# A change to a kernel

A Trainium2 kernel in raw Bass for eight cores. Each change is traced through the code before it is run; then its result is given, and at the end why.

## The inputs

From the reference program:

~~~python
D_MODEL = 1024
BATCH = 1
SEQ = 1024
DEPTH = 1
ATT_HEAD_DIM = 64
ATT_HEADS_PER_GROUP = 8
ATT_GROUPS = ((128, 1), (512, 4), (2048, 16))
ATT_N_HEADS = ATT_HEADS_PER_GROUP * len(ATT_GROUPS)
ATT_WIDTH = ATT_N_HEADS * ATT_HEAD_DIM
ATT_OUT_WIDTH = ATT_HEADS_PER_GROUP * ATT_HEAD_DIM
ATT_BLOCK = 128
ROPE_THETA = 500000.0
ROPE_DIM = ATT_HEAD_DIM // 4
HGRN_EXPAND = 128
HGRN_HEADS = D_MODEL // HGRN_EXPAND
HGRN_KEY_DIM = HGRN_EXPAND
HGRN_VAL_DIM = D_MODEL // HGRN_HEADS
HGRN_WIDTH = HGRN_HEADS * HGRN_KEY_DIM
HGRN_V_WIDTH = HGRN_HEADS * HGRN_VAL_DIM
HGRN_CHUNK = 64
N_BRANCH = 2
MIX_IN_WIDTH = 3 * ATT_WIDTH + 2 * HGRN_WIDTH + 2 * HGRN_V_WIDTH + N_BRANCH * D_MODEL
D_FF = 2816
PLE_DIM = 256
ALPHA = (2 * DEPTH) ** 0.25
BETA = (8 * DEPTH) ** -0.25
LN_EPS = 1e-5
RMS_EPS = 1e-6
kernel_name = "hybrid_dilated_attn_hgrn2_macaron_deepnorm"
_drawn_inputs = setup_inputs
def setup_inputs(seed: int = 0) -> dict:
    key = jax.random.key(seed)
    ks = jax.random.split(key, 24)
    f32 = jnp.float32
    def nrm(k, shape, scale):
        return jax.random.normal(k, shape, f32) * scale
    def gain(k, shape):
        return 1.0 + 0.05 * jax.random.normal(k, shape, f32)
    def bias(k, shape):
        return 0.02 * jax.random.normal(k, shape, f32)
    x = jax.random.normal(ks[0], (BATCH, SEQ, D_MODEL), f32)
    p = jax.random.normal(ks[1], (DEPTH, BATCH, SEQ, PLE_DIM), f32)
    start = jax.random.randint(ks[2], (BATCH, 1), 0, 4096, dtype=jnp.int32)
    positions = start + jnp.arange(SEQ, dtype=jnp.int32)[None, :]
    return {
        "x": x,
        "p": p,
        "positions": positions,
        "ffn1_w_in": nrm(ks[3], (DEPTH, D_MODEL, 2 * D_FF), D_MODEL ** -0.5),
        "ffn1_w_out": nrm(ks[4], (DEPTH, D_FF, D_MODEL), BETA * D_FF ** -0.5),
        "ln1_g": gain(ks[5], (DEPTH, D_MODEL)),
        "ln1_b": bias(ks[6], (DEPTH, D_MODEL)),
        "w_mix_in": nrm(ks[7], (DEPTH, D_MODEL, MIX_IN_WIDTH), D_MODEL ** -0.5),
        "hgrn_lb_logits": nrm(ks[8], (DEPTH + 1, HGRN_WIDTH), 0.5),
        "hgrn_norm_g": gain(ks[9], (DEPTH, HGRN_V_WIDTH)),
        "w_proj_attn": nrm(ks[10], (DEPTH, ATT_OUT_WIDTH, D_MODEL), ATT_OUT_WIDTH ** -0.5),
        "w_proj_hgrn": nrm(ks[11], (DEPTH, HGRN_V_WIDTH, D_MODEL), HGRN_V_WIDTH ** -0.5),
        "w_mix_out": nrm(ks[12], (DEPTH, D_MODEL, D_MODEL), BETA * D_MODEL ** -0.5),
        "ln2_g": gain(ks[13], (DEPTH, D_MODEL)),
        "ln2_b": bias(ks[14], (DEPTH, D_MODEL)),
        "ffn2_w_in": nrm(ks[15], (DEPTH, D_MODEL, 2 * D_FF), D_MODEL ** -0.5),
        "ffn2_w_out": nrm(ks[16], (DEPTH, D_FF, D_MODEL), BETA * D_FF ** -0.5),
        "ln3_g": gain(ks[17], (DEPTH, D_MODEL)),
        "ln3_b": bias(ks[18], (DEPTH, D_MODEL)),
        "ple_w_proj": nrm(ks[19], (DEPTH, PLE_DIM, D_MODEL), BETA * PLE_DIM ** -0.5),
        "ple_w_gate": nrm(ks[20], (DEPTH, D_MODEL, D_MODEL), D_MODEL ** -0.5),
    }
def setup_inputs(seed=0):
    import zlib
    import numpy as np
    out = dict(_drawn_inputs(seed))
    spreads = {}
    factors = {'hgrn_lb_logits': 6.108, 'hgrn_norm_g': 7.347, 'ln2_b': 2.962, 'ln3_b': 3.028}
    for name, (base, spread) in spreads.items():
        noise = np.random.default_rng([zlib.crc32(name.encode()), seed]).standard_normal(out[name].shape)
        drawn = base * np.exp(spread * noise) if base else spread * noise
        out[name] = __import__('jax').numpy.asarray(drawn.astype(out[name].dtype))
    for name, factor in factors.items():
        out[name] = (out[name] * factor).astype(out[name].dtype)
    return out
~~~

## The kernel

This version passes the check below. Parts that the changes do not touch are left out, as marked.

~~~python
import math
import numpy as np
import concourse.bass as bass
from concourse import mybir
from contextlib import ExitStack
F32 = mybir.dt.float32
F32R = mybir.dt.float32r
I32 = mybir.dt.int32
ACT = mybir.ActivationFunctionType
ALU = mybir.AluOpType
CORES = 8
P = 128
SEQ = 1024
# ... lines 14 to 16 left out
HALF = 512
KT = DM // P
TT = SEQ // P
D_FF = 2816
FT = D_FF // P
FFN_STEPS = FT // 2
# ... lines 23 to 39 left out
RAW_SLOTS = 4
# ... lines 41 to 43 left out
K2 = FT // 2
# ... lines 45 to 47 left out
RAW_BEFORE = 2 * FT // RAW_SLOTS
MORE_OUT = 3
RAW_RING = RAW_SLOTS + MORE_OUT
# ... lines 51 to 58 left out
class Weights:
    def __init__(self, nc, ctx, dram):
        self.dram = dram
        self.raw = ctx.enter_context(nc.sbuf_tensor("w_raw", [P, RAW_SLOTS, DM], F32))
# ... lines 63 to 67 left out
        self.raw_ready = [ctx.enter_context(nc.semaphore(f"w_raw_ready{s}")) for s in range(RAW_SLOTS)]
        self.hi_ready = ctx.enter_context(nc.semaphore("w_hi_ready"))
        self.ready = ctx.enter_context(nc.semaphore("w_ready"))
        self.used = ctx.enter_context(nc.semaphore("w_used"))
    def raw_place(self, u):
        at = u - FIRST_UNIT
        if u >= ATT_BASE:
            s = u % RAW_SLOTS
            loads = RAW_BEFORE + ring_loads((s - RAW_FIRST) % RAW_SLOTS, len(STEPS)) + (u - ATT_BASE) // RAW_SLOTS + 1
        elif at % RAW_RING < RAW_SLOTS:
            s, loads = (RAW_FIRST + at % RAW_RING) % RAW_SLOTS, RAW_BEFORE + ring_loads(at % RAW_RING, at + 1)
        else:
            s, loads = at % RAW_RING - RAW_SLOTS, EARLY_USES + ring_loads(at % RAW_RING, at + 1)
            return self.out_raw[:, s, :], self.out_raw_ready[s], loads
        return self.raw[:, s, :], self.raw_ready[s], loads
    def load(self, sp, base, j, given=None):
# ... lines 84 to 90 left out
    def load_step(self, sp, at, cols, src):
        place, arrived, _ = self.raw_place(FIRST_UNIT + at)
        sp.dma_start(place[:, cols], src).then_inc(arrived, 16)
# ... lines 94 to 112 left out
    def wait(self, pe, base, j):
        pe.wait_ge(self.ready, base + j - FIRST_UNIT + 1 + RAW_SLOTS)
# ... lines 115 to 128 left out
        def sb(n, shape, dt=F32):
            return ctx.enter_context(nc.sbuf_tensor(f"{name}_{n}", shape, dt))
# ... lines 131 to 234 left out
MIXED_FROM, MIXED = 74, 3
STEPS = [("out", n) for n in range(MIXED_FROM)]
for n in range(MIXED):
    STEPS += [("fill", n), ("out", MIXED_FROM + n)]
assert MIXED_FROM + MIXED == OUT_UNITS
STEPS += [("fill", n) for n in range(MIXED, FILL_UNITS)]
STEP_AT = {what: at for at, what in enumerate(STEPS)}
(P1, P6, P5, P2, P7, P3, P4) = range(7)
PRODUCT_ORDER = (P1, P6, P2, P5, P3, P7, P4)
PRODUCT_BANK = {P1: 0, P6: 4, P2: 0, P5: 4, P3: 4, P7: 0, P4: 0}
READ_BEFORE = {j: max((x for x in range(j) if PRODUCT_BANK[PRODUCT_ORDER[x]] == PRODUCT_BANK[PRODUCT_ORDER[j]]), default=None) for j in range(7)}
def step_loads(at):
    what, n = STEPS[at]
    if what == "fill":
        return 1
    return 1 + (PRODUCT_ORDER[n // K2] not in (P5, P7)) + (RAW_SLOTS <= n < K2)
def ring_loads(place, before):
    return sum(step_loads(at) for at in range(before) if at % RAW_RING == place)
T1_BEHIND = 8
# ... lines 254 to 260 stand in the diff
READ_AT = {25: 1, 36: 2, 45: 3, 57: 4, 67: 5, LAST_STEP + 3: 6}
COPY_AT = K2 + 4
ADD_AT = {**{38 + t: ("U", t, 1) for t in range(4)}, **{49 + t: ("V", 4 + t, 1) for t in range(4)}, **{53 + t: ("U", 4 + t, 0) for t in range(4)}}
ADDS = [ADD_AT[at] for at in sorted(ADD_AT)]
STATISTICS = {58: ((0, (0, 1)), (1, (0, 1))), 59: ((2, (0, 1)), (3, (0, 1))), 71: ((4, (1,)), (5, (1,))), 72: ((6, (1,)), (7, (1,))),
              LAST_STEP + 3: ((4, (0,)), (5, (0,))), LAST_STEP + 4: ((6, (0,)), (7, (0,)))}
MOMENTS = {59: (0,), LAST_STEP + 4: (1, 2)}
DEVIATIONS = {61: (0,), LAST_STEP + 7: (1, 2)}
SCALES = {62: (0,), LAST_STEP + 5: (1, 2)}
ROWS = {63: 0, 64: 1, 65: 2, 66: 3, LAST_STEP + 8: 4, LAST_STEP + 9: 5, LAST_STEP + 10: 6}
TURNED_AT = {0: (65, 66, 66, 67, 68, 68, 69, 70), 1: (88, 88, 89, 89, 90, 90, 91, 91), 2: KT * (len(STEPS) - 1,)}
TURNS_AT = {at: [KT * group + k for k, x in enumerate(steps) if x == at] for group, steps in TURNED_AT.items() for at in steps}
SPREAD_AT = {min(at + AHEAD, len(STEPS) + EARLY - 1): parts for at, parts in TURNS_AT.items()}
FILL_KEPT = {min(STEP_AT["fill", 4 * b + 3] + 4, len(STEPS) + EARLY - 1): b for b in range(len(FILL_BLOCKS))}
WARM_START, WARM_NORM = 14, (10, 11)
# ... lines 276 to 279 left out
LAST_PAIR = FT - 1
# ... lines 281 to 283 left out
EARLY_TOKENS = {(0, 0): P1, (1, 0): P2, (0, 1): X12_FORM, (1, 1): P3}
EARLY_BLOCKS = [(p, row, part) for part in range(2) for p in range(EARLY_PAIRS) for row in range(2)]
EARLY_PRODUCTS = [(p, row, part, half) for half in range(2) for p, row, part in EARLY_BLOCKS]
LATER = [(p, j) for p in range(EARLY_PAIRS, FT) for j in range(FORMS)]
EARLY_AT = {what: n + 1 for n, what in enumerate(EARLY_PRODUCTS)}
PRODUCT_AT = {what: len(EARLY_PRODUCTS) + n + 1 for n, what in enumerate(LATER)}
PRODUCT_AT.update({(p, EARLY_FORM[row, part]): EARLY_AT[p, row, part, 1] for p, row, part in EARLY_BLOCKS})
PRODUCT_AT.update({(1, j): EARLY_AT[1, 1, 0, 1] for j in (P1, P7, P3)})
PRODUCTS = len(EARLY_PRODUCTS) + len(LATER)
FORM_AT = {(p, EARLY_FORM[row, part]): n + 1 for n, (p, row, part) in enumerate(EARLY_BLOCKS)}
FORM_AT.update({what: len(EARLY_BLOCKS) + n + 1 for n, what in enumerate(LATER)})
X_ORDER = (P1, P2, X12_FORM, P3, P5, P6, P7, P4)
FIRST_PIECES = KT // 2
X_PIECES = {j: FIRST_PIECES if j == P1 else 2 for j in X_ORDER}
X_AT = {what: n + 1 for n, what in enumerate((j, h) for j in X_ORDER for h in range(X_PIECES[j]))}
# ... lines 299 to 305 stand in the diff
    f = p // 2 + K2 * (p % 2)
    return 6 * (f // 2) + 2 * (f % 2) + kind
def out_unit(f):
    return 6 * (f // 2) + 4 + f % 2
def ffn_block(nc, K, name):
    W, ps, hT_hi, hT_lo, ident = K.W, K.ps, K.hT_hi, K.hT_lo, K.ident
    with ExitStack() as ctx:
        def sb(n, shape, dt=F32):
            return ctx.enter_context(nc.sbuf_tensor(f"{name}_{n}", shape, dt))
        def at(n, shape, place, dt=F32):
            return nc.alloc_sbuf_tensor_at(f"{name}_{n}", shape, dt, offset=place)
        def sem(n):
            return ctx.enter_context(nc.semaphore(f"{name}_{n}"))
        acc = K.acc
# ... lines 320 to 326 stand in the diff
        odd_raw = at("odd_raw", [P, FORMS, HALF], arena + ODD_BYTES)
        tiles8 = at("tiles", [P, 8, HALF], arena + 2 * ODD_BYTES)
        even_hi, even_lo = (w[:, :, :].rearrange("p s (h n) -> p (s h) n", n=HALF) for w in (W.hi, W.lo))
        even_raw = at("even_raw", [P, FORMS, HALF], W.lo_place)
        spare = [at(f"spare{x}", [P, HALF], place + FORMS * HALF * F32_BYTES)[:, :] for x, place in enumerate((W.hi_place, W.lo_place))]
        first_sum, p5_sum = (spare[0], tiles8[:, 0, :]), (spare[1], tiles8[:, 1, :])
        u_sum, p7_sum, silu_left, silu_right, g_left, g_right = (tiles8[:, n, :] for n in range(2, 8))
        def x_form(n, place):
            size = KT // 2 * HALF * F32_BYTES
            return at(f"{n}_hi", [P, KT // 2, HALF], place, F32R), at(f"{n}_lo", [P, KT // 2, HALF], place + size, F32R)
        x_size = KT * HALF * F32_BYTES
        T1, T2, T3 = (x_form(n, place) for n, place in (("t1", K.acc_place + x_size), ("t2", K.acc_place), ("t3", K.own_place)))
        top, bottom, left, right = slice(0, KT // 2), slice(KT // 2, KT), slice(0, HALF), slice(HALF, SEQ)
        def quarter(rows, cols):
            return hT_hi[:, rows, cols], hT_lo[:, rows, cols]
        XF = {P1: quarter(top, right), P2: quarter(bottom, right), P3: quarter(top, left), P4: quarter(bottom, left),
              P5: T1, P6: T2, P7: T3}
        hi_raw, lo_raw = at("hi_raw", [P, KT, SEQ], K.h_place), at("lo_raw", [P, KT, SEQ], K.h_place + KT * SEQ * F32_BYTES)
# ... lines 345 to 348 left out
        X21 = lo_raw[:, bottom, left]
        T_raw = hi_raw[:, bottom, left]
# ... lines 351 to 368 left out
        g_hi, g_lo = hT_hi[:, :, right], hT_lo[:, :, right]
        def g_raw(n):
            return W.raw_place(FIRST_UNIT + STEP_AT["out", n])[0][:, right]
# ... lines 372 to 377 left out
        def w_in(p, kind):
            return W.raw_ready[2 * ((p + 1) % 2) + kind]
        def a_block(p, j):
            return {P1: w_raw(p, 0)[:, left], P2: w_raw(p, 0)[:, right], P4: w_raw(p, 1)[:, right]}[j]
        def early_block(p, row, part):
            return w_raw(p, row)[:, (left, right)[part]]
        def early_bank(p, row, half):
            return bank(p, ((P1, P5), (P6, P7))[row][half])
        def bank(p, j):
            return ps[4 * (p % 2) + FORM_BANK[j]][:, :]
        zeros = tiles8[:, 7, 0:P]
        s_tile, s_first = at("s_tile", [P, HALF], K.own_place + x_size)[:, :], (tiles8[:, 0, :], tiles8[:, 1, :])
        acc_tiles = at("acc_tiles", [P, 8, HALF], K.acc_place + TT // 2 * DM * F32_BYTES)
        def weight_sum(kind, x):
            if kind == "T1":
                return hi_raw[:, x, left] if x < KT else (hi_raw[:, 4, right], lo_raw[:, 4, right], lo_raw[:, 5, right])[x - KT]
            if kind == "T3":
                return lo_raw[:, x, left] if x < KT else (lo_raw[:, 6, right], lo_raw[:, 7, right], rest[:, 0, :])[x - KT]
            return acc_tiles[:, x, :] if x < KT else hi_raw[:, 5 + x - KT, right]
        tok_high, tok_ready, x_sum, x_diff = sem("tok_high"), sem("tok_ready"), sem("x_sum"), sem("x_diff")
        x_in = [sem(f"x_in{n}") for n in range(4)]
        gated_out, t_made, t_out = sem("gated_out"), sem("t_made"), sem("t_out")
        s_made, gated_in, s4_out, t_in, added = x_sum, x_in[1], x_in[0], x_in[2:4], x_diff
        S_MADE, GATED_IN, S4_OUT, T_IN, ADDED = 6, 16, 32, 16, 3
        left_in = [[K.ring_ready[2 * p + row] for row in range(2)] for p in range(EARLY_PAIRS)]
        first_in = [x_in[0], x_in[1], K.ring_ready[4], K.ring_ready[5]]
        sum_made, w_high, w_ready, product_done = sem("sum_made"), sem("w_high"), sem("w_ready"), sem("product_done")
        first_kept, p5_kept, p7_kept, left_silu, right_silu = (sem(n) for n in ("first_kept", "p5_kept", "p7_kept", "left_silu", "right_silu"))
        combined = sem("combined")
        right_step, g_left_made = sem("right_step"), sem("g_left_made")
        right_stored, left_stored = sem("right_stored"), sem("left_stored")
        acc_ready, res_ready, out_free, fill_free = (sem(n) for n in ("acc_ready", "res_ready", "out_free", "fill_free"))
        L = LayerNorm(nc, ctx, K, name, 0, y)
        K.fill_free, K.y_ready, K.low_ready = fill_free, L.y_ready, L.low_ready
        side = RopeTables(nc, ctx, K, positions)
# ... lines 413 to 417 left out
        def c21_made(p):
            return p + 3 if p < EARLY_PAIRS else 3 * p + 1
# ... lines 420 to 425 left out
        def g_right_made(p):
            return 3 * (p - EARLY_PAIRS) + 3
        def kept(p):
            return p - EARLY_PAIRS + 1
# ... lines 430 to 436 left out
        def rows_of(n):
            kind, x = PRODUCT_ORDER[n // K2], n % K2
            if kind in (P1, P2, P4):
                return K.g_rows[2 * x + (kind != P1), :, right if kind == P4 else left]
            return K.s_rows[(P5, P6, P7, P3).index(kind), x, :, :]
        def weights_of(n):
# ... lines 443 to 445 left out
            return W.dram[out_unit(x if kind == P1 else x + K2), :, left if kind in (P1, P2) else right]
        def sum_of(at):
            what, n = STEPS[at] if at < len(STEPS) else ("attention", 0)
            kind = {P6: "T2", P5: "T1", P7: "T3"}.get(PRODUCT_ORDER[n // K2]) if what == "out" else None
            return None if kind is None else (kind, n % K2)
        def width_at(at):
            return HALF if at < len(STEPS) and STEPS[at][0] == "out" else DM
        def s_count(x, n):
            return S_MADE + 4 * x + n
        @block.sync
        def _(sp):
# ... lines 457 to 468 left out
            def store_right(p):
                sp.dma_start(K.g_rows[p, :, right], g_right).then_inc(right_stored, 16)
            def store_left(p):
                sp.dma_start(K.g_rows[p, :, left], g_left).then_inc(left_stored, 16)
            def store(p):
                sp.wait_ge(right_step, g_right_made(p))
                store_right(p)
                sp.wait_ge(g_left_made, kept(p))
                store_left(p)
            def store_s(kind, x, src, done):
                sp.dma_start(K.s_rows[(P5, P6, P7, P3).index(kind), x, :, :], src).then_inc(done, 16)
            def store_first_sums():
                for n, (kind, src) in enumerate(((P5, s_first[1]), (P7, s_first[0]), (P6, s_tile))):
                    sp.wait_ge(s_made, s_count(0, n + 1))
                    store_s(kind, 0, src, gated_out)
                sp.wait_ge(s_made, s_count(0, 4))
                store_s(P3, 0, g_left, s4_out)
# ... lines 486 to 494 stand in the diff
                sp.wait_ge(right_stored, 16 * (2 * x + 1))
                sp.dma_start(s_tile, K.g_rows[2 * x, :, right]).then_inc(gated_in, 16)
            def store_s1(x):
                sp.wait_ge(s_made, s_count(x, 4))
                store_s(P5, x, s_tile, gated_out)
            def store_sums(p):
# ... lines 501 to 507 stand in the diff
                if at >= RAW_RING:
                    sp.wait_ge(W.ready, at - RAW_RING + 1 + RAW_SLOTS)
# ... lines 510 to 515 stand in the diff
                if n == 6 * K2:
                    sp.wait_ge(t_out, 16 * K2)
                if PRODUCT_ORDER[n // K2] not in (P5, P7):
                    W.load_step(sp, at, left, weights_of(n))
# ... lines 520 to 526 stand in the diff
                    sp.dma_start(weight_sum("T3", n), W.dram[out_unit(n), :, right]).then_inc(W.raw_place(FIRST_UNIT + at)[1], 16)
            def load_blocks(x):
                if x >= 2:
                    sp.wait_ge(t_in[x % 2], T_IN + 32 * (x // 2))
                for kind, cols in (("T1", left), ("T3", right)):
                    sp.dma_start(weight_sum(kind, x), W.dram[out_unit(x), :, cols]).then_inc(t_in[x % 2], 16)
            def store_t4(x):
                sp.wait_ge(t_made, SUM_AT["T4", x])
                sp.dma_start(K.t_rows[x, :, :], weight_sum("T4", x)).then_inc(t_out, 16)
            def load_half(p, row, part):
                src = W.dram[in_unit(p, row), :, (left, right)[part]]
                sp.dma_start(early_block(p, row, part), src).then_inc((left_in[p][row], w_in(p, row))[part], 16)
            load_half(0, 0, 0)
            for k in (1, 3):
                sp.dma_start(X11[:, k, :], K.xT_dram[k, :, left]).then_inc(first_in[k], 16)
            for p, row in ((0, 1), (1, 0), (1, 1)):
                load_half(p, row, 0)
            sp.dma_start(X21, K.xT_dram[bottom, :, left].rearrange("k p n -> p k n")).then_inc(x_in[2], 16)
# ... lines 545 to 547 left out
            sp.dma_start(X12[:, :, :], K.xT_dram[top, :, right].rearrange("k p n -> p k n")).then_inc(x_in[3], 16)
            sp.wait_ge(x_in[0], 16)
            sp.dma_start(X22[:, :, :], K.xT_dram[bottom, :, right].rearrange("k p n -> p k n")).then_inc(x_in[0], 16)
            sp.dma_start(ident[:, :], K.ident_dram).then_inc(K.const_ready, 16)
            L.loads(sp)
            for p in range(EARLY_PAIRS):
                next_w(p + 2)
                sp.wait_ge(combined, u_made(p))
                store_left(p)
            for p in range(EARLY_PAIRS):
                sp.wait_ge(combined, c21_made(p))
                store_right(p)
            sp.wait_ge(product_done, EARLY_AT[1, 1, 0, 1])
            sp.wait_ge(left_stored, 16)
            sp.wait_ge(right_stored, 16)
            for tile, cols in ((s_first[0], left), (s_tile, right)):
                sp.dma_start(tile, K.g_rows[0, :, cols]).then_inc(gated_in, 16)
            for p in range(2 * EARLY_PAIRS, FT):
                next_w(p)
                if p - 3 >= EARLY_PAIRS:
                    store(p - 3)
                    store_sums(p - 3)
                else:
                    store_first_sums()
            for n in range(2):
                for j in (P1, P2, P4):
                    sp.wait_ge(w_ready, FORM_AT[LAST_PAIR - 1, j])
                sp.wait_ge(sum_made, sums_made(LAST_PAIR))
                load_step(n)
            store(LAST_PAIR - 2)
            store_sums(LAST_PAIR - 2)
            for n in range(2, 4):
                for j in (P1, P2, P4):
                    sp.wait_ge(w_ready, FORM_AT[LAST_PAIR, j])
                sp.wait_ge(sum_made, sums_made(FT))
# ... lines 583 to 601 stand in the diff
                if 0 <= at - T4_OUT < K2:
                    store_t4(at - T4_OUT)
            for j in range(EARLY + RAW_SLOTS):
                W.load(sp, ATT_BASE, j)
        @block.scalar
        def _(act):
            def hi(p, j):
                if j in SUM_OF:
                    act.wait_ge(sum_made, sums_made(p) + SUM_OF[j])
                    src = w_sum(p, j)
                else:
                    act.wait_ge(w_in(p, int(j == P4)), 16 * (p // 2 + 1))
                    src = a_block(p, j)
                made(act, p - 2, j)
                act.activation(w_form(p, j)[0], src, ACT.Copy).then_inc(w_high, 1)
# ... lines 617 to 623 left out
            def early_silu(p, half):
                act.wait_ge(product_done, EARLY_AT[p, 0, 1, half])
                if p:
                    act.wait_ge(combined, (u_made, c21_made)[half](p - 1))
# ... lines 628 to 634 left out
            def keep_first(p):
                made(act, p, P1)
                if p == EARLY_PAIRS + 1:
                    act.wait_ge(gated_out, 48)
                if p - 2 >= EARLY_PAIRS:
                    act.wait_ge(combined, u_made(p - 2))
                act.activation(first_sum[p % 2], bank(p, P1), ACT.Copy).then_inc(first_kept, 1)
            def keep_p5(p):
                made(act, p, P5)
                if p - 2 >= EARLY_PAIRS:
                    act.wait_ge(right_step, p57_made(p - 2))
                act.activation(p5_sum[p % 2], bank(p, P5), ACT.Copy).then_inc(p5_kept, 1)
            def keep_p7(p):
                made(act, p, P7)
                if p > EARLY_PAIRS:
                    act.wait_ge(right_step, p57_made(p - 1))
                act.activation(p7_sum, bank(p, P7), ACT.Copy).then_inc(p7_kept, 1)
            def silu_c11(p):
                made(act, p, P2)
                if p > EARLY_PAIRS:
                    act.wait_ge(g_left_made, kept(p - 1))
                else:
                    act.wait_ge(combined, u_made(p - 1))
                act.activation(silu_left, bank(p, P2), ACT.Silu).then_inc(left_silu, 1)
            def silu_c12(p):
                act.wait_ge(combined, c12_made(p))
                act.activation(silu_right, silu_right, ACT.Silu).then_inc(right_silu, 1)
            def g_to_hi(n):
                W.arrived(act, FIRST_UNIT + STEP_AT["out", n])
                if n < G_SLOTS:
                    made(act, LAST_PAIR, P1)
# ... lines 666 to 668 left out
            for k in (0, 2):
                act.dma_start(X11[:, k, :], K.xT_dram[k, :, left]).then_inc(first_in[k], 16)
# ... lines 671 to 704 left out
            for p in range(2, LAST_PAIR):
# ... lines 706 to 717 left out
            p = LAST_PAIR
# ... lines 719 to 723 left out
            keep_p5(p)
            W.split_hi(act, FIRST_UNIT, 3, HALF)
            g_to_hi(0)
            silu_c11(p)
            for n in range(1, 4):
                g_to_hi(n)
            keep_p7(p)
            silu_c12(p)
            for at in range(4, len(STEPS) + EARLY):
                if sum_of(at) is None:
                    W.split_hi(act, FIRST_UNIT, at, width_at(at))
                else:
                    act.wait_ge(t_made, SUM_AT[sum_of(at)])
                    W.split_hi(act, FIRST_UNIT, at, HALF, weight_sum(*sum_of(at)))
# ... lines 738 to 743 stand in the diff
                        else:
                            act.wait_ge(product_done, PRODUCTS + t + 1)
                        act.activation(u_sums[:, t, :], ps[PRODUCT_BANK[P1] + t][:, :], ACT.Copy).then_inc(out_free, 1)
                if at in X_AGAIN:
                    t = X_AGAIN.index(at)
                    if t == 0:
                        made(act, LAST_PAIR, P6)
                    if t == TT // 2:
                        act.wait_ge(t_out, 16 * K2)
                    act.dma_start(acc[:, t, :], K.x_dram[:, t, :]).then_inc(acc_ready, 16)
                if at == SIDE_SCALAR_AT:
                    side.scalar(act)
                for group in DEVIATIONS.get(at, ()):
                    L.deviations(act, group)
# ... lines 758 to 769 left out
        def _(pool):
            def sums(p):
# ... lines 772 to 776 left out
                pool.tensor_tensor(s1, u[:, left], u[:, right], ALU.add).then_inc(sum_made, 1)
                made(pool, p - 2, P6)
                pool.wait_ge(sum_made, sums_made(p) + 1)
                pool.tensor_tensor(s2, s1, a[:, left], ALU.subtract).then_inc(sum_made, 1)
                made(pool, p - 2, P7)
                pool.tensor_tensor(s3, a[:, left], u[:, left], ALU.subtract).then_inc(sum_made, 1)
                made(pool, p - 2, P3)
                pool.wait_ge(sum_made, sums_made(p) + 2)
                pool.tensor_tensor(s4, a[:, right], s2, ALU.subtract).then_inc(sum_made, 1)
            def right_half(p):
                pool.wait_ge(p5_kept, kept(p))
                pool.wait_ge(p7_kept, kept(p))
                pool.wait_ge(right_stored, 16 * p)
                pool.wait_ge(s_made, s_count(p // 2, p % 2))
                pool.tensor_tensor(g_right, p5_sum[p % 2], p7_sum, ALU.add).then_inc(right_step, 1)
                pool.wait_ge(right_step, p57_made(p))
                pool.wait_ge(combined, u_made(p))
                pool.tensor_tensor(g_right, g_right, u_sum, ALU.add).then_inc(right_step, 1)
                pool.wait_ge(right_step, c22_made(p))
                pool.wait_ge(right_silu, p + 1)
                pool.tensor_tensor(g_right, g_right, silu_right, ALU.mult).then_inc(right_step, 1)
            def left_half(p):
                pool.wait_ge(combined, c21_made(p))
                pool.wait_ge(left_silu, p + 1)
                pool.tensor_tensor(g_left, g_left, silu_left, ALU.mult).then_inc(g_left_made, 1)
# ... lines 802 to 808 left out
            for p in range(EARLY_PAIRS, FT):
                if p < LAST_PAIR:
# ... lines 811 to 819 left out
        def _(dve):
# ... lines 821 to 833 left out
            def early_gated(p, half):
                dve.wait_ge(product_done, EARLY_AT[p, 1, 1, half])
                dve.wait_ge((left_silu, right_silu)[half], p + 1)
                if p:
                    dve.wait_ge((left_stored, right_stored)[half], 16 * p)
                dve.tensor_tensor((g_left, g_right)[half], early_bank(p, 1, half), (silu_left, silu_right)[half], ALU.mult).then_inc(combined, 1)
# ... lines 840 to 850 left out
            def u_of(p):
                made(dve, p, P6)
                dve.wait_ge(first_kept, kept(p))
                if p > EARLY_PAIRS:
                    dve.wait_ge(right_step, c22_made(p - 1))
                    dve.wait_ge(combined, c21_made(p - 1))
                dve.tensor_tensor(u_sum, bank(p, P6), first_sum[p % 2], ALU.add).then_inc(combined, 1)
            def c12(p):
                made(dve, p, P3)
                dve.wait_ge(combined, u_made(p))
                if p > EARLY_PAIRS:
                    dve.wait_ge(right_step, g_right_made(p - 1))
                else:
                    dve.wait_ge(combined, c21_made(p - 1))
                dve.tensor_tensor(silu_right, bank(p, P3), u_sum, ALU.add).then_inc(combined, 1)
            def c21(p):
                made(dve, p, P4)
                dve.wait_ge(left_stored, 16 * p)
                if p % 2:
                    dve.wait_ge(s_made, s_count(p // 2, 1))
                else:
                    dve.wait_ge(s4_out, S4_OUT + 16 * (p // 2))
                dve.tensor_tensor(g_left, bank(p, P4), u_sum, ALU.add).then_inc(combined, 1)
            def first_sums():
                s3, s1 = s_first
                dve.wait_ge(product_done, EARLY_AT[1, 1, 0, 1])
                dve.wait_ge(combined, c21_made(EARLY_PAIRS - 1))
                dve.wait_ge(gated_in, GATED_IN + 32)
                dve.tensor_tensor(s1, s_tile, g_right, ALU.add).then_inc(s_made, 1)
                dve.tensor_tensor(s3, s3, s_tile, ALU.subtract).then_inc(s_made, 1)
                dve.wait_ge(s_made, s_count(0, 2))
                dve.tensor_tensor(s_tile, g_right, s3, ALU.subtract).then_inc(s_made, 1)
                dve.wait_ge(left_stored, 32)
                dve.wait_ge(s_made, s_count(0, 3))
                dve.tensor_tensor(g_left, g_left, s_tile, ALU.subtract).then_inc(s_made, 1)
            def s3_of(x):
                dve.wait_ge(right_step, g_right_made(2 * x))
# ... lines 888 to 898 stand in the diff
                dve.tensor_tensor(g_left, g_left, s_tile, ALU.subtract).then_inc(s_made, 1)
            def s1_of(x):
                dve.wait_ge(gated_in, GATED_IN + 32 + 16 * x)
                dve.tensor_tensor(s_tile, s_tile, g_right, ALU.add).then_inc(s_made, 1)
            def g_to_lo(n):
                dve.wait_ge(tok_high, X_SPLITS + n + 1)
                dve.tensor_tensor(g_lo[g_place(n)], g_raw(n), g_hi[g_place(n)].bitcast(F32), ALU.subtract).then_inc(tok_ready, 1)
            def weights_sum(kind, x):
                tile = weight_sum(kind, x)
                if kind == "T1" and x < RAW_SLOTS:
                    dve.wait_ge(t_in[x % 2], T_IN + 32 * (x // 2 + 1))
                    ins = dve.tensor_tensor(tile, weight_sum("T3", x), tile, ALU.subtract)
                elif kind == "T1":
                    W.arrived(dve, FIRST_UNIT + x)
                    ins = dve.tensor_tensor(tile, weight_sum("T3", x), W.raw_place(FIRST_UNIT + x)[0][:, left], ALU.subtract)
                elif kind == "T4":
                    u = FIRST_UNIT + STEP_AT["out", 2 * K2 + x]
                    W.arrived(dve, u)
                    ins = dve.tensor_tensor(tile, W.raw_place(u)[0][:, 0:HALF], tile, ALU.subtract)
                else:
                    u = FIRST_UNIT + STEP_AT["out", K2 + x]
                    W.arrived(dve, u)
                    dve.wait_ge(t_made, SUM_AT["T1", x])
                    ins = dve.tensor_tensor(tile, W.raw_place(u)[0][:, 0:HALF], weight_sum("T1" if kind == "T2" else "T3", x), ALU.subtract)
                ins.then_inc(t_made, 1)
            def read(j):
                kind = PRODUCT_ORDER[j]
                for t in range(4):
# ... lines 927 to 930 left out
                    sums, u, v = ps[PRODUCT_BANK[kind] + t][:, :], u_sums[:, t, :], v_sums[:, t, :]
# ... lines 932 to 946 left out
            def add(what, row, c):
# ... lines 948 to 950 left out
                dve.scalar_tensor_tensor(a, (u_sums if what == "U" else v_sums)[:, row % 4, :], 0.5, a, ALU.mult, ALU.add).then_inc(added, 1)
            dve.sem_inc(W.ready, RAW_SLOTS)
# ... lines 953 to 974 left out
                lo(2, j)
            early_gated(0, 1)
            x_lo(P7)
            lo(2, P2)
            x_lo(P4)
            early_gated(1, 1)
            for j in (P7, P3, P4):
                lo(2, j)
            for p in range(2, LAST_PAIR):
                lo(p + 1, P1)
                lo(p + 1, P6)
                u_of(p)
                if p == EARLY_PAIRS:
                    first_sums()
# ... lines 989 to 995 stand in the diff
                    s1_of(p // 2 - 1)
                for j in (P3, P4):
                    lo(p + 1, j)
                c12(p)
                c21(p)
            p = LAST_PAIR
            W.split_lo(dve, FIRST_UNIT, 0, HALF)
            W.split_lo(dve, FIRST_UNIT, 1, HALF)
            u_of(p)
            s3_of(K2 - 1)
            W.split_lo(dve, FIRST_UNIT, 2, HALF)
            W.split_lo(dve, FIRST_UNIT, 3, HALF)
            for n in range(4):
# ... lines 1009 to 1019 stand in the diff
                    weights_sum("T4", at - 2 * K2)
# ... lines 1021 to 1031 stand in the diff
                        dve.wait_ge(gated_out, 48 * K2)
                    side.vector(dve, SIDE_AT.index(at))
                if at in READ_AT:
                    read(READ_AT[at])
                if at in ADD_AT:
                    add(*ADD_AT[at])
                for t, halves in STATISTICS.get(at, ()):
                    dve.wait_ge(out_free, 20 if t < 4 else 24 if halves == (1,) else 28)
                    L.statistics(dve, t, halves)
                for group in MOMENTS.get(at, ()):
                    L.moments(dve, group)
                for group in SCALES.get(at, ()):
                    L.scales(dve, group)
                for part in SPREAD_AT.get(at - 1, []):
                    if part >= KT or part % 2:
                        L.low(dve, part)
            for part in SPREAD_AT[len(STEPS) + EARLY - 1]:
                L.low(dve, part)
        @block.tensor
        def _(pe):
# ... lines 1052 to 1078 left out
            def one(p, j):
                pe.wait_ge(w_ready, FORM_AT[p, j])
                if j == P2:
                    pe.wait_ge(first_kept, kept(p))
                elif j == P3:
                    pe.wait_ge(p5_kept, kept(p))
                elif j == P4:
                    pe.wait_ge(p7_kept, kept(p))
                elif j == P1:
                    pe.wait_ge(left_silu, p - 1)
                else:
                    pe.wait_ge(combined, {P6: u_made, P5: c12_made, P7: c21_made}[j](p - 2))
# ... lines 1091 to 1104 left out
            def out_step(at, n):
# ... lines 1106 to 1110 left out
                for t in range(4):
                    if x == 0 and j < 2:
                        pair = LAST_PAIR - 1 + j
                        if t == 0:
                            pe.wait_ge(left_silu, pair + 1)
                        else:
                            pe.wait_ge(combined, (u_made, c12_made, c21_made)[t - 1](pair))
# ... lines 1118 to 1129 left out
                    for low in L.low_ready:
                        pe.wait_ge(low, KT // 2)
                if n % 4 == 0:
                    if n < 8:
                        pe.wait_ge(out_free, 20)
                    else:
                        pe.wait_ge(fill_free, n // 4 - 1)
                kind, index = FILL_BLOCKS[n // 4]
                piece = Piece(FIRST_UNIT + at, kind, index, 0, OWN, n % 4)
                project(pe, K, piece, ps[FILL_BANKS[n // 4 % 2]]).then_inc(W.used, 1)
            pe.wait_ge(K.const_ready, 16)
            for at, (what, n) in enumerate(STEPS):
                W.wait(pe, FIRST_UNIT, at)
                (out_step if what == "out" else fill_step)(at, n)
                for part in TURNS_AT.get(at, []):
# ... lines 1145 to 1151 stand in the diff
        def sb(n, shape, dt=F32):
            return ctx.enter_context(nc.sbuf_tensor(f"rope_{n}", shape, dt))
        self.K, self.positions, self.angle, self.x = K, positions, K.sin, K.cos
        self.turns = K.gates[:, 0:ROPE_COLS]
        self.cols, self.freq = sb("cols", [P, 2]), sb("freq", [P, ROPE_HALF])
        self.loaded, self.ready = ctx.enter_context(nc.semaphore("rope_loaded")), ctx.enter_context(nc.semaphore("rope_ready"))
        self.setup = Step(ctx.enter_context(nc.semaphore("rope_setup")))
    def loads(self, sp):
        sp.dma_start(self.positions[:, 0:SEQ], self.K.positions_dram.broadcast_to([P, SEQ])).then_inc(self.loaded, 16)
        sp.dma_start(self.positions[:, SEQ:ROPE_COLS], self.K.own_positions_dram).then_inc(self.loaded, 16)
        sp.dma_start(self.cols[:, :], self.K.rope_cols_dram).then_inc(self.loaded, 16)
        sp.dma_start(self.freq[:, :], self.K.rope_freq_dram.broadcast_to([P, ROPE_HALF])).then_inc(self.loaded, 16)
    def vector(self, dve, part):
        angle, turns, x, after = self.angle[:, :], self.turns, self.x[:, :], self.setup.after
# ... lines 1166 to 1342 left out
def attention_block(nc, K):
# ... lines 1344 to 1353 left out
    with ExitStack() as ctx:
        def sb(n, shape, dt=F32):
            return ctx.enter_context(nc.sbuf_tensor(f"att_{n}", shape, dt))
# ... lines 1357 to 1382 left out
        def _(sp):
            sp.dma_start(mask[:, :], K.att_mask_dram).then_inc(mask_ready, 16)
            for n in range(EARLY + RAW_SLOTS, ATT_UNITS + EARLY + RAW_SLOTS):
# ... lines 1386 to 1652 left out
    def whole(kind, index, parts, after=None):
# ... lines 1654 to 1720 left out
def hgrn_block(nc, K):
# ... lines 1722 to 1728 left out
    with ExitStack() as ctx:
        def sb(n, shape, dt=F32):
            return ctx.enter_context(nc.sbuf_tensor(f"hg_{n}", shape, dt))
# ... lines 1732 to 1771 left out
        def _(sp):
# ... lines 1773 to 1778 left out
            for n in range(EARLY + RAW_SLOTS, HGRN_UNITS):
# ... lines 1780 to 1794 left out
            first_more = LENT_SLOTS + RAW_SLOTS
# ... lines 1796 to 2104 left out
RING = LENT_SLOTS + RAW_SLOTS + MORE_SLOTS + TT - LENT_SLOTS
OUT_USES = [EARLY_USES * (s < 6) + (ring_loads(RAW_SLOTS + s, len(STEPS)) if s < MORE_OUT else 0) for s in range(RING)]
SPLIT_SLOTS = 2 * SLOTS
def tail_raw(K, u):
# ... lines 2109 to 2112 left out
    if slot < RAW_SLOTS:
        return K.W.raw[:, (TAIL_BASE + slot) % RAW_SLOTS, :]
    slot -= RAW_SLOTS
# ... lines 2116 to 2128 left out
def tail_block(nc, K, out):
# ... lines 2130 to 2136 left out
    with ExitStack() as ctx:
        def sb(n, shape, dt=F32):
            return ctx.enter_context(nc.sbuf_tensor(f"tail_{n}", shape, dt))
# ... lines 2140 to 2186 left out
        def _(sp):
# ... lines 2188 to 2191 left out
            for u in range(LENT_SLOTS + RAW_SLOTS + MORE_SLOTS, TAIL_UNITS):
# ... lines 2193 to 2491 left out
def decoder_layer(nc, drams, out):
    with ExitStack() as ctx:
        K = Core()
        K.ps = [ctx.enter_context(nc.psum_tensor(f"bank{b}", [P, HALF], F32)) for b in range(8)]
        def sb(n, shape, dt=F32):
            return ctx.enter_context(nc.sbuf_tensor(n, shape, dt))
# ... lines 2498 to 2515 left out
        K.g_rows = nc.dram_tensor("g_rows", [FT, P, SEQ], F32).ap()
# ... lines 2517 to 2563 left out
    before = (RES - 1 - r)[:, None] + RES * np.arange(SCORES_RES - P)[None, :]
# ... lines 2565 to 2582 left out
    at = 0
# ... lines 2584 to 2668 left out
~~~

## The check

Each version is built for the chip and then run in the instruction-level simulator with its race detector on. The run must end, and the outputs must be finite and agree with the reference within bounds. A version can fail by a data race, a semaphore race, a deadlock, NaN or inf, wrong values, a read of memory that it has not written, or a refusal by the build. The simulator fills memory that was never written with NaN and refuses most reads of bytes that still belong to an earlier tile.

## Change 1, to the kernel above

~~~diff
--- before.py
+++ after.py
@@ -254,7 +254,7 @@
 SUM_OPS = []
 for at in range(4, 3 * K2):
     x = at + 1 - K2
-    SUM_OPS += [("T1", at)] * (at < K2) + [("T2", x)] * (0 <= x < K2) + [("T4", at - 2 * K2)] * (at >= 2 * K2) + [("T3", x)] * (0 <= x < K2)
+    SUM_OPS += [("T2", x)] * (0 <= x < K2) + [("T4", at - 2 * K2)] * (at >= 2 * K2) + [("T1", at)] * (at < K2) + [("T3", x)] * (0 <= x < K2)
     SUM_OPS += [("T1", at - T1_BEHIND)] * (0 <= at - T1_BEHIND < RAW_SLOTS)
 SUM_AT = {what: n + 1 for n, what in enumerate(SUM_OPS)}
 LAST_STEP = STEP_AT["out", OUT_UNITS - 1]
@@ -299,7 +299,8 @@
 X_SPLITS = len(X_AT)
 EARLY_USES = 1
 G_SLOTS = KT // 2
-T4_OUT, SIDE_LOADS = 30, 20
+T4_OUT, SIDE_LOADS = 30, 25
+S4_AT, S4_STORED, S1_AT, S1_STORED = 5, 12, 11, 19
 ODD_BYTES = FORMS * HALF * F32_BYTES
 ARENA = 2 * ODD_BYTES + 8 * HALF * F32_BYTES
 def in_unit(p, kind):
@@ -320,7 +321,7 @@
         arena = K.arena_place
         y, positions = sb("y", [P, 4, HALF]), sb("positions", [P, ROPE_COLS], I32)
         W.out_raw, W.out_raw_ready = sb("out_raw", [P, MORE_OUT, DM]), K.ring_ready[:MORE_OUT]
-        u_sums, rest = sb("u_sums", [P, 4, HALF]), sb("rest", [P, 2, HALF])
+        rest, u_sums = sb("rest", [P, 2, HALF]), sb("u_sums", [P, 4, HALF])
         v_sums = y
         assert nc.sbuf_base >= arena + ARENA
         odd_hi, odd_lo = at("odd_hi", [P, FORMS, HALF], arena, F32R), at("odd_lo", [P, FORMS, HALF], arena + ODD_BYTES, F32R)
@@ -486,9 +487,10 @@
             def store_s3(x):
                 sp.wait_ge(s_made, s_count(x, 1))
                 store_s(P7, x, s_tile, gated_out)
-            def store_s2_s4(x):
+            def store_s2(x):
                 sp.wait_ge(s_made, s_count(x, 2))
                 store_s(P6, x, s_tile, gated_out)
+            def store_s4(x):
                 sp.wait_ge(s_made, s_count(x, 3))
                 store_s(P3, x, g_left, s4_out)
                 sp.wait_ge(gated_out, 48 * x + 32)
@@ -501,7 +503,8 @@
                 if p % 2 == 0:
                     store_s3(p // 2)
                 else:
-                    store_s2_s4(p // 2)
+                    store_s2(p // 2)
+                    store_s4(p // 2)
                     store_s1(p // 2)
             def load_step(at):
                 what, n = STEPS[at]
@@ -510,6 +513,8 @@
                     last, m = STEPS[at - RAW_RING]
                     if last == "out":
                         sp.wait_ge(tok_ready, X_SPLITS + m + 1)
+                    if RAW_SLOTS <= at - RAW_RING < K2:
+                        sp.wait_ge(t_made, SUM_AT["T1", at - RAW_RING])
                 if what == "fill":
                     W.load_step(sp, at, slice(0, DM), W.dram[FILL_BASE + n, :, :])
                     return
@@ -520,7 +525,12 @@
                 if n < K2:
                     sp.wait_ge(left_stored, 16 * (2 * n + 1))
                 elif n == K2:
+                    sp.wait_ge(gated_out, 48 * (K2 - 1))
+                elif n == 2 * K2 - 1:
+                    sp.wait_ge(gated_out, 48 * (K2 - 1) + 32)
+                elif n == 3 * K2:
                     sp.wait_ge(gated_out, 48 * K2)
+                elif n == 4 * K2:
                     sp.wait_ge(s4_out, S4_OUT + 16 * K2)
                 W.load_step(sp, at, right, rows_of(n))
                 if RAW_SLOTS <= n < K2:
@@ -583,19 +593,24 @@
                 load_step(n)
             store(LAST_PAIR - 1)
             store_sums(LAST_PAIR - 1)
-            store(LAST_PAIR)
             made(sp, LAST_PAIR, P4)
-            sp.wait_ge(right_stored, 16 * FT)
-            sp.wait_ge(left_stored, 16 * FT)
-            for at in range(RAW_SLOTS, RAW_RING):
+            load_step(RAW_SLOTS)
+            sp.wait_ge(right_step, g_right_made(LAST_PAIR))
+            store_right(LAST_PAIR)
+            load_step(RAW_SLOTS + 1)
+            sp.wait_ge(combined, c21_made(LAST_PAIR))
+            load_step(RAW_SLOTS + 2)
+            sp.wait_ge(g_left_made, kept(LAST_PAIR))
+            store_left(LAST_PAIR)
+            store_s2(K2 - 1)
+            for at in range(RAW_RING, len(STEPS)):
                 load_step(at)
-            store_s2_s4(K2 - 1)
-            for at in range(RAW_RING, RAW_RING + 2):
-                load_step(at)
-            store_s1(K2 - 1)
-            for at in range(RAW_RING + 2, len(STEPS)):
-                load_step(at)
+                if at == S4_STORED:
+                    store_s4(K2 - 1)
+                if at == S1_STORED:
+                    store_s1(K2 - 1)
                 if at == SIDE_LOADS:
+                    sp.wait_ge(gated_out, 48 * K2)
                     side.loads(sp)
                 if 0 <= at - RAW_RING - 2 < RAW_SLOTS:
                     load_blocks(at - RAW_RING - 2)
@@ -738,6 +753,8 @@
                 if at < len(STEPS) and STEPS[at][0] == "out":
                     g_to_hi(STEPS[at][1])
                 if at == COPY_AT:
+                    act.wait_ge(s4_out, S4_OUT + 16 * K2)
+                    act.wait_ge(s_made, s_count(K2 - 1, 4))
                     for t in range(4):
                         if t == 3:
                             W.done(act, FIRST_UNIT, STEP_AT["out", K2 - 1])
@@ -888,11 +905,12 @@
                 dve.wait_ge(g_left_made, kept(2 * x))
                 dve.wait_ge(gated_out, 48 * x)
                 dve.tensor_tensor(s_tile, g_left, g_right, ALU.subtract).then_inc(s_made, 1)
-            def s2_s4_of(x):
+            def s2_of(x):
                 dve.wait_ge(right_step, g_right_made(2 * x + 1))
                 dve.wait_ge(gated_out, 48 * x + 16)
                 dve.wait_ge(s_made, s_count(x, 1))
                 dve.tensor_tensor(s_tile, g_right, s_tile, ALU.subtract).then_inc(s_made, 1)
+            def s4_of(x):
                 dve.wait_ge(g_left_made, kept(2 * x + 1))
                 dve.wait_ge(left_stored, 16 * (2 * x + 2))
                 dve.wait_ge(s_made, s_count(x, 2))
@@ -989,7 +1007,8 @@
                 elif p % 2:
                     s3_of(p // 2)
                 else:
-                    s2_s4_of(p // 2 - 1)
+                    s2_of(p // 2 - 1)
+                    s4_of(p // 2 - 1)
                 for j in (P5, P2, P7):
                     lo(p + 1, j)
                 if p % 2 == 0 and p > EARLY_PAIRS:
@@ -1009,11 +1028,9 @@
                 g_to_lo(n)
             c12(p)
             c21(p)
-            s2_s4_of(K2 - 1)
+            s2_of(K2 - 1)
             for at in range(4, len(STEPS) + EARLY):
                 x = at + 1 - K2
-                if at < K2:
-                    weights_sum("T1", at)
                 if 0 <= x < K2:
                     weights_sum("T2", x)
                 if 2 * K2 <= at < 3 * K2:
@@ -1021,11 +1038,15 @@
                 W.split_lo(dve, FIRST_UNIT, at, width_at(at), sum_of(at) and weight_sum(*sum_of(at)))
                 if at < len(STEPS) and STEPS[at][0] == "out":
                     g_to_lo(STEPS[at][1])
+                if at < K2:
+                    weights_sum("T1", at)
                 if 0 <= x < K2:
                     weights_sum("T3", x)
                 if 0 <= at - T1_BEHIND < RAW_SLOTS:
                     weights_sum("T1", at - T1_BEHIND)
-                if at == 6:
+                if at == S4_AT:
+                    s4_of(K2 - 1)
+                if at == S1_AT:
                     s1_of(K2 - 1)
                 if at in SIDE_AT:
                     if at == SIDE_AT[0]:
@@ -1145,7 +1166,7 @@
                     if part >= LN_SHARED and LN_BANKS[part] in FILL_BANKS:
                         pe.wait_ge(fill_free, len(FILL_BLOCKS) - 1)
                     L.turn(pe, part)
-X_AGAIN = [14, 16, 18, 20, 41, 42, 43, 44]
+X_AGAIN = [24, 26, 28, 30, 41, 42, 43, 44]
 SIDE_AT, SIDE_SCALAR_AT = [34, 42, 44], 50
 class RopeTables:
     def __init__(self, nc, ctx, K, positions):
~~~

### Trace

1. The hunks, in order.
 - `SUM_OPS`: at each `at`, T1 moves behind T2 and T4 and stays before T3.
 - Constants: `SIDE_LOADS` 20→25; new `S4_AT=5`, `S4_STORED=12`, `S1_AT=11`, `S1_STORED=19`.
 - SBUF: `rest` and `u_sums` swap allocation order.
 - SP: `store_s2_s4` is split into `store_s2` and `store_s4`.
 - SP `load_step`: new wait on `t_made`; the `gated_out`/`s4_out` gates are staggered over n = 11, 21, 33, 44.
 - SP tail: the pair-21 stores are interleaved with steps 4 to 6, and S4 and S1 are stored after steps 12 and 19.
 - ACT: two waits at `COPY_AT`.
 - DVE: `s2_s4_of` is split, T1 moves behind the splits, S4 goes to at=5 and S1 to at=11.
 - `X_AGAIN`: first four entries become 24..30.

2. Constants: FT=22, K2=11, LAST_PAIR=21, RAW_RING=7, RAW_SLOTS=4. COPY_AT=15. `PRODUCT_ORDER` = P1,P6,P2,P5,P3,P7,P4, so n 0-10 is P1, 11-21 P6, 22-32 P2, 33-43 P5, 44-54 P3, 55-65 P7, 66-76 P4.

3. Does the order of `SUM_OPS` match DVE? Per `at`, DVE issues T2, T4, (split), T1(at), T3, then T1(at-8). The list gives T2, T4, T1, T3, T1(at-8). `at` = 10 has x=0: T2(0), T1(10), T3(0), T1(2); DVE does the same. T1(0..3) are made at 8..11; T2(x) is made at 10+x, so T1(0) at 8, T1(3) at 11 and T2(3) at 13. T2(4) at 14 needs T1(4) from at=4. The counts agree.

4. T1(4..10) reads `W.raw_place(FIRST_UNIT + x)[0][:, left]` after the split. Could the ring reload come first? The place of step x is reloaded by step x+7, x in 4..10, that is at 11..17. `load_step` waits `W.ready`, and T1 now runs after `split_lo`, so that wait no longer covers T1. The added line `if RAW_SLOTS <= at - RAW_RING < K2: sp.wait_ge(t_made, SUM_AT["T1", at - RAW_RING])` covers exactly 11..17. The tail of `split_lo` and the g read are covered by `W.ready` and `tok_ready`. This closes.

5. Does T1 read the other operand, `weight_sum("T3", x)`, safely, and is its arrival known? It is loaded with `then_inc(W.raw_place(FIRST_UNIT + at)[1], 16)` and `W.arrived` waits the ring count, which `step_loads` sets to 3 for n 4..10: left, right and T3. `step_loads` and `load_step` are unchanged here. Places 4, 5, 6 then 0, 1, 2, 3 (steps 7 to 10) follow. Closed.

6. The T1 destinations. T1(8) writes `hi_raw[:,4,right]`, T1(9) `lo_raw[:,4,right]`, T1(10) `lo_raw[:,5,right]`; T3 tile 10 is `rest[:,0,:]`. g_hi and g_lo are `hT_hi[:, :, right]` and `hT_lo[:, :, right]`, and `hi_raw` is at K.h_place. Tile names and `g_place` are unchanged. The change moves T1(at) after `g_to_lo(at)`, a later write by the same engine; nothing new reads these bytes earlier. ACT reads T1 under `t_made`. Closed.

7. The `rest`/`u_sums` swap: sizes are 4 KiB and 8 KiB per partition, the total unchanged. They matter through the arena overlay: `assert nc.sbuf_base >= arena + ARENA`, so `y`, `positions`, `out_raw`, `rest`, `u_sums` may lie under odd_hi, odd_lo and tiles8, ending with tiles8. `tiles8` is the last 16 KiB of the arena. With `rest` first, `u_sums` lies at the later addresses, possibly over tiles8 slots. The COPY_AT waits for `s4_out` and `s_made` full fit this: ACT writes `u_sums` over tiles holding g_left (tile 6) and g_right (tile 7).

8. What does `rest` overlay now? In the arena order `y` (8 KiB), `positions` (4×ROPE_COLS bytes), `out_raw` (12 KiB), `rest`, `u_sums`. FORMS is in left-out lines; seven forms (P1..P7) make ODD_BYTES 14 KiB and ARENA 44 KiB. y 0-8 KiB; ROPE_COLS is left out but exceeds 1024, so positions takes 4 KiB or a little more: 8-12+; out_raw 12+ to 24+; rest 24+ to 28+; u_sums 28+ to 36+. This sum is 36 KiB plus, short of 44, so either FORMS or other allocations ahead of `arena_place` differ, or the arena starts below `y`. If the arena starts earlier and the end is the same, the last 16 KiB holds tiles8 0-7: u_sums covers the last 8 KiB, tiles 4 to 7 (silu_left, silu_right, g_left, g_right), `rest` tiles 2 and 3 (u_sum, p7_sum), and out_raw reaches to tiles 0 and 1 and odd_lo. That is conditional on the left-out placement.

9. Under that layout, check the new early loads. `out_raw` slots are written by steps 4, 5, 6. Step 4 now loads after `made(sp, LAST_PAIR, P4)` only; previously it waited for all pair-21 stores. Slot 0 would cover odd_lo or earlier, finished once the P4 product is done. Step 5 comes after `right_step` g_right_made(21), so p5_sum, p7_sum and u_sum's right use are finished. Step 6 comes after `combined` c21_made(21), so u_sum's last reader is done. These gates are exactly ordered by tile: step 6 for the tiles holding p5_sum (tile 1, also covered by right_step) and the later u_sum. Does `load_step(4)` also write `weight_sum("T3", 4)` = `lo_raw[:,4,left]`? That is token memory outside the arena; lo_raw overlays hT_lo, whose P3/P4 quarters (left) are read by PE until the pair-21 P4 product. `made(sp, LAST_PAIR, P4)` precedes it; steps 5 and 6 follow.

10. `rest[:,0,:]` is written by the T3 load of step 10, after `load_step(6)`'s waits, hence after c21_made(21) and right_step 21: tiles u_sum, p7_sum are free. If it lay instead over silu tiles, `g_left_made(21)` precedes step 7 as well. Over g_left or g_right it would be a race, but the COPY_AT waits point to u_sums as the tile there. `rest[:,1,:]` has no use printed in the changed code.

11. Where does u_sums get its other hazards? Writing at COPY_AT waits `s4_out` >= 32+16·11 and `s_made` >= s_count(10,4) = 6+44 = 50. The S1 result is in `s_tile`, at own_place + x_size, not in the arena. g_right is read by s1_of(10), last; g_left is read by the S4 store, and by `store_left(21)`. Does ACT know that store_left(21) and store_right(21) finished reading? `s4_of` waits `left_stored, 16*(2x+2)` = 352 = 16·22 before overwriting g_left, so through s_made it is transitive. `store_right(21)`: g_right read by DMA. `gated_in` chain: `store_s4` waits `gated_out 48x+32`, then `right_stored 16*(2x+1)` = 16·21, then reads g_rows[20] to s_tile. That covers pair 20, not 21. Who waits for right_stored 16·22? The old `sp.wait_ge(right_stored, 16 * FT)` is removed.

12. Follow this. `store_right(21)` is issued on SP before steps 5 and on, with g_right as source. ACT's u_sums write at 15 covers tile 7 only if the layout is as in step 8, t=3. Is there another waiter? `load_step` for n<K2 waits `left_stored, 16*(2n+1)`. Rows of P1 use `K.g_rows[2x, :, left]`; P2 (n=22..32) use g_rows[2x+1, :, left]; P4 (n=66..76) use g_rows[2x+1, :, right], reading g_rows[21, right] at n=76. For P2, n=32 reads g_rows[21,left]: `left_stored` 352 is waited by DVE's s4_of, whose s_made is waited by SP in `store_s4`. That closes.

13. For P4's n=76, SP needs right_stored ≥ 352. Printed SP waits after pair 21: `right_stored 16*(2x+1)` with x=10 gives 336 only. With one counter and DMAs in flight, 336 could be reached by mixtures, but 352 is never required by any printed line. DMA completion is not FIFO per the Trainium skill, and a DMA reading what another wrote needs a wait on its semaphore. Also the 336 wait is itself now ambiguous: store_right(20) and store_right(21) are both issued, both increment `right_stored`, when SP waits 336 in `store_s4(10)`. Stores 20 and 21 can both be outstanding: 320 + part of 20 + part of 21 can reach 336. Before, the 352 wait came first.

14. Does something order store_right(20) before store_right(21)? Pool `right_half(p)` has `pool.wait_ge(right_stored, 16 * p)`; for p=21 that is 336, before g_right is written. store_right(21) waits right_step of that, so store 20 is fully landed before 21 is issued. The 336 wait is then satisfied by earlier increments alone. Closed; the g_rows[20] read is ordered.

15. Back to 352. DVE `s2_of(10)` and `s1_of(10)` only read g_right, so no write by them collides. The last visible potential conflicts are the u_sums write at 15 over g_right and the g_rows[21,right] read at n=76, about 60 steps after. The lines between `if what == "fill"` and the `left_stored` gate have `if n == 6 * K2: sp.wait_ge(t_out, 16 * K2)`, no right_stored. The lines at 516 to 519 are printed in the diff context as `if RAW...` neighbours: after `W.load_step(sp, at, left, weights_of(n))` come `if n < K2`, `elif`s, then the row load. None waits 352. So the P4 rows load has no visible direct edge from the pair-21 right store.

16. Is there an indirect edge? The right_stored sem is waited by Pool at 16·p (maximum 336), DVE early_gated, SP `wait_ge(right_stored, 16)` and store_s4. Left-out ACT and PE lines have little reason to wait for it. A race detector that follows semaphores would find store_right(21)'s DRAM write unordered with the n=76 read of `K.g_rows[21, :, right]`.

17. Deadlock check of the staggered gates. n=11 is at 11: waits gated_out 480, from stores for x≤9: fine. S4 store follows step 12: its s_made 49 comes from DVE at=5; DVE at=5 needs raw steps ≤5, loaded. S1 needs gated_in after step 12; DVE at=11 needs step 11, loaded before; S1 blocks DVE until SP passes step 12. Step 12's wait is `W.ready` for step 5 and T1(5), both earlier. Fine. n=21 waits 512: store_s2(10) is issued. S1 stored after step 19 needs W.ready ≤12; DVE at 12 follows at=11. COPY_AT=15 on ACT waits s4_out and s_made 50: DVE at 11 needs ACT hi of ≤11. Fine. load_blocks at 9..12 feed T1(0..3), made at 8..11: T1(0) at DVE at=8 needs SP to have passed step 9, which needs W.ready for step 2. Fine; T1(3) at 11 needs load_blocks(3) after step 12, which waits t_in[1] for x=1 only. Fine.

18. Staggered data: P6 rows x=10 at n=21 wait 512 (S3 and S2 of x=10); P6 row x≤9 wait 480. P5 and P7 wait 528 at n=33; P3 waits s4_out at 44. Is 512 unambiguous? S1 of x=10 is issued after step 19, before n=21's wait: three stores of x=10 (S3, S2, S1) share `gated_out`. But SP's `store_s4` already waited 48·10+32 = 512 before S1's s_tile reload, so 512 precedes. Closed.

19. The side loads: now after step 25 with gated_out 528. `positions` overlay is covered by made and by the tail gates. `X_AGAIN` at 24..30 writes acc[:,0:4], outside the arena; moved later only. `acc` T2 forms use P6 of pair 21, waited by `made(act, LAST_PAIR, P6)`. Closed.

20. Weighing. The counts, T1 reordering and ring waits close. The removed `right_stored, 16 * FT` wait leaves the last right-half store with no printed completion wait before `g_rows[21, :, right]` is read at n=76, and before g_right's bytes may be reused. That is an ordering fault rather than a value fault, since the store lands long before in time. The forecast is a data race; what remains uncertain is left-out lines that could carry a wait.

Verdict before the run: it fails with a data race (chance of passing: 35 in 100).

### Result

The version passed the check.

## Why change 1 passed

A near version failed with a data race:

~~~text
RaceCondition: Single-core race (core 0)
WRITE(ffn1_u_sums) without proper synchronization with prior op READ(ffn1_tiles_53) that updates ffn1_x_in0 to 208, but this WRITE only waited on ffn1_x_in0 >= 192. The prior op is SDMA packets on HWDGE queue of SP (qSPDynamicHW) engines 0,1,2,3,4,5,6,7,8,9,10,11,12,13,14,15 (#199 on engine 0).
Prior Instruction I-516 :  SP DMACopy wait:S[ffn1_x_sum]>=49 out=[dt.float32@s_rows_set+2818048:[[512, 128], [1, 512]]] in=[dt.float32@ffn1_tiles_53_set+3072:[[4096, 128], [1, 512]]] queue=qSPDynamicHW mode=Copy oob_is_err=True cce_op=AluOpType.bypass single_packet=False ant_dge_precooked=True  update:S[ffn1_x_in0]+=16
[cut]
~~~

From that version to this one:

~~~diff
--- before.py
+++ after.py
@@ -301,5 +301,5 @@
 G_SLOTS = KT // 2
 T4_OUT, SIDE_LOADS = 30, 25
-S4_AT, S4_STORED, S1_AT, S1_STORED = 7, 15, 15, 22
+S4_AT, S4_STORED, S1_AT, S1_STORED = 5, 12, 11, 19
 ODD_BYTES = FORMS * HALF * F32_BYTES
 ARENA = 2 * ODD_BYTES + 8 * HALF * F32_BYTES
@@ -322,5 +322,5 @@
         y, positions = sb("y", [P, 4, HALF]), sb("positions", [P, ROPE_COLS], I32)
         W.out_raw, W.out_raw_ready = sb("out_raw", [P, MORE_OUT, DM]), K.ring_ready[:MORE_OUT]
-        u_sums, rest = sb("u_sums", [P, 4, HALF]), sb("rest", [P, 2, HALF])
+        rest, u_sums = sb("rest", [P, 2, HALF]), sb("u_sums", [P, 4, HALF])
         v_sums = y
         assert nc.sbuf_base >= arena + ARENA
@@ -394,5 +394,5 @@
                 return hi_raw[:, x, left] if x < KT else (hi_raw[:, 4, right], lo_raw[:, 4, right], lo_raw[:, 5, right])[x - KT]
             if kind == "T3":
-                return lo_raw[:, x, left] if x < KT else (lo_raw[:, 6, right], lo_raw[:, 7, right], rest[:, 1, :])[x - KT]
+                return lo_raw[:, x, left] if x < KT else (lo_raw[:, 6, right], lo_raw[:, 7, right], rest[:, 0, :])[x - KT]
             return acc_tiles[:, x, :] if x < KT else hi_raw[:, 5 + x - KT, right]
         tok_high, tok_ready, x_sum, x_diff = sem("tok_high"), sem("tok_ready"), sem("x_sum"), sem("x_diff")
@@ -754,4 +754,6 @@
                     g_to_hi(STEPS[at][1])
                 if at == COPY_AT:
+                    act.wait_ge(s4_out, S4_OUT + 16 * K2)
+                    act.wait_ge(s_made, s_count(K2 - 1, 4))
                     for t in range(4):
                         if t == 3:
~~~

The riskiest place is ACT's copy into `u_sums` at step 15, because the S4 and S1 work of pair 20/21 now runs late over arena tiles. The near run's `s_rows` offset 2818048 / 65536 = 43 = 3·11 + 10, which is P3, x = 10. Its source offset 3072 / 512 is tile 6, `g_left`. So the unfinished reader is `store_s4(10)`: it waits `s_made` 49 and raises `s4_out` (`x_in[0]`) to 32 + 16·11 = 208. The `u_sums` write was known to be behind only 192, the count `c21(20)` waits for.

The passing version adds `act.wait_ge(s4_out, S4_OUT + 16 * K2)`, exactly 208, before the copies. It also adds `act.wait_ge(s_made, s_count(K2 - 1, 4))`, 50, which puts S1's read of `g_right` first. Moving S4's store from after step 15 to after step 12 and S1 to 11 brings both counts forward, but timing alone orders nothing. With `rest` allocated first, `u_sums` lies 4 KiB higher and likely still over these tiles.

The rule, from the message: a compute write over the source of an SP DMA needs that DMA's full count, or, as below, that of a later SP DMA on the same 16 engines.

On a chip. No chip run of this version is shown, and a pass in the simulator leaves that open.

The trace in hindsight. Steps 7 and 11 found the `COPY_AT` guard and closed `g_left`. Step 15 says truly that no printed line waits for 352 on `right_stored`. Steps 13, 16 and 20 went wrong: they took this to mean that nothing orders `store_right(21)`. Step 8's conditional layout, on which step 12 leans, does not hold either: it would put the near version's `u_sums`, 4 KiB lower, on tiles 2 to 5, and the message puts it over tile 6.

`store_right(21)` and `store_s4(10)` are both 128-partition DMAs on SP, so each uses all 16 engines, and the S4 store is issued later. The Trainium skill's page on DMA bandwidth and descriptors says that a semaphore increment lands only after every earlier write of that SDMA engine. So `sp.wait_ge(s4_out, S4_OUT + 16 * K2)` at n = 44 also covers the g_rows[21] right half before n = 76. ACT's wait for 208 covers the read of `g_right` as well.

Step 13 cited that completion is not FIFO, whose example is a later k = 1 DMA, and that a dependent DMA needs a wait on the first one's semaphore. It did not ask what the full count of a later DMA on the same 16 engines implies. The passing version removes the 352 wait but does not have the fault; that the detector accepts this route is likely.

To carry over. When a change drops a DMA completion wait, check whether a later DMA issued on the same queue and the same 16 engines is waited for in full before the reuse. When a buffer is laid over a DMA's source, check that the writer waits for that DMA's last count, or for the full count of a later DMA on the same queue and the same 16 engines.
